# Padding the split fp32r operand tiles to a 288-column pitch, with the conv buffers and the MoE position table moved onto shared SBUF

A Trainium2 kernel in raw Bass, reviewed for correctness before it was run.

## The reference

~~~python
import jax, jax.numpy as jnp
from jax import lax
import numpy as np
D_MODEL = 1024
BATCH = 1
SEQ = 256
DEPTH = 2
DEC_BATCH = 8
DEC_SEQ = 1
PAST_LEN = 2048
PAGE_SIZE = 128
D_CONV = D_MODEL // 2
CONV_W = 3
RET_HEADS = 4
RET_DK = 128
RET_DV = 128
D_RET = RET_HEADS * RET_DK
RET_CHUNK = 128
ROPE_BASE = 10000.0
D_FF = 3584
N_EXPERTS = 8
TOP_K = 2
D_EXPERT = 3584
D_PLE = 256
EPS = 1e-6
N_IN = 3 * D_CONV + 4 * D_RET + 2 * D_MODEL
N_DENSE = (DEPTH + 1) // 2
N_MOE = DEPTH // 2
kernel_name = "hybrid_conv_retention_moe_decoder_step"
def rms_norm(x, g):
    x32 = x.astype(jnp.float32)
    y = x32 * lax.rsqrt(jnp.mean(x32 * x32, axis=-1, keepdims=True) + EPS) * g.astype(jnp.float32)
    return y.astype(x.dtype)
def rope(x, pos):
    half = x.shape[-1] // 2
    inv = ROPE_BASE ** (-jnp.arange(half, dtype=jnp.float32) / half)
    ang = pos[:, None] * inv[None, :]
    cos = jnp.cos(ang)[None, :, None, :]
    sin = jnp.sin(ang)[None, :, None, :]
    x1, x2 = x[..., :half], x[..., half:]
    return jnp.concatenate([x1 * cos - x2 * sin, x2 * cos + x1 * sin], axis=-1)
def short_conv(u, buf, w):
    T = u.shape[1]
    full = jnp.concatenate([buf.astype(u.dtype), u], axis=1)
    y = w[0] * full[:, 0:T]
    for j in range(1, CONV_W):
        y = y + w[j] * full[:, j:j + T]
    return y, full[:, T:]
def retention_chunk(q, k, v, state, log_gamma):
    L = q.shape[1]
    idx = jnp.arange(L, dtype=jnp.float32)
    diff = idx[:, None] - idx[None, :]
    mask = diff >= 0
    decay = jnp.where(mask[None], jnp.exp(jnp.where(mask, diff, 0.0)[None] * log_gamma[:, None, None]), 0.0)
    scores = jnp.einsum('blhd,bmhd->bhlm', q, k) * decay[None]
    intra = jnp.einsum('bhlm,bmhe->blhe', scores, v)
    q_dec = jnp.exp((idx + 1.0)[:, None] * log_gamma[None, :])
    inter = jnp.einsum('blhd,bhde->blhe', q, state) * q_dec[None, :, :, None]
    k_dec = jnp.exp((L - 1.0 - idx)[:, None] * log_gamma[None, :])
    new_state = jnp.exp(L * log_gamma)[None, :, None, None] * state + jnp.einsum(
        'blhd,blhe->bhde', k * k_dec[None, :, :, None], v)
    return intra + inter, new_state
def retention(q, k, v, state, log_gamma):
    b, T, h, dk = q.shape
    dv = v.shape[-1]
    chunk = RET_CHUNK if T % RET_CHUNK == 0 else T
    n = T // chunk
    if n == 1:
        return retention_chunk(q, k, v, state, log_gamma)
    to_chunks = lambda a: a.reshape(b, n, chunk, h, a.shape[-1]).transpose(1, 0, 2, 3, 4)
    def step(s, inp):
        qc, kc, vc = inp
        o, s2 = retention_chunk(qc, kc, vc, s, log_gamma)
        return s2, o
    s_final, o = lax.scan(step, state, (to_chunks(q), to_chunks(k), to_chunks(v)))
    return o.transpose(1, 0, 2, 3, 4).reshape(b, T, h, dv), s_final
def swiglu(h, w_gu, w_down):
    g, u = jnp.split(h @ w_gu, 2, axis=-1)
    return (jax.nn.silu(g) * u) @ w_down
def moe(h, w_router, w_gu, w_down):
    logits = (h @ w_router).astype(jnp.float32)
    top_v, top_i = lax.top_k(logits, TOP_K)
    top_w = jax.nn.softmax(top_v, axis=-1)
    gates = jnp.sum(jax.nn.one_hot(top_i, N_EXPERTS, dtype=jnp.float32) * top_w[..., None], axis=-2)
    gates = gates.astype(h.dtype)
    out = jnp.zeros_like(h)
    for e in range(N_EXPERTS):
        out = out + gates[:, e:e + 1] * swiglu(h, w_gu[e], w_down[e])
    return out
def mixer(xn, conv_buf, ret_state, pos, w_in, conv_w, w_conv_out, w_ret_out, w_o, log_gamma):
    b, T, _ = xn.shape
    z = xn @ w_in
    cuts = [D_CONV, 2 * D_CONV, 3 * D_CONV,
            3 * D_CONV + D_RET, 3 * D_CONV + 2 * D_RET, 3 * D_CONV + 3 * D_RET, 3 * D_CONV + 4 * D_RET,
            3 * D_CONV + 4 * D_RET + D_MODEL]
    cb, cc, ch, q, k, v, g, ga, gr = jnp.split(z, cuts, axis=-1)
    conv_out, new_buf = short_conv(cc * ch, conv_buf, conv_w)
    a = (cb * conv_out) @ w_conv_out
    q = rope(q.reshape(b, T, RET_HEADS, RET_DK).astype(jnp.float32), pos)
    k = rope(k.reshape(b, T, RET_HEADS, RET_DK).astype(jnp.float32), pos) * (RET_DK ** -0.5)
    v = v.reshape(b, T, RET_HEADS, RET_DV).astype(jnp.float32)
    o, new_state = retention(q, k, v, ret_state.astype(jnp.float32), log_gamma)
    mu = jnp.mean(o, axis=-1, keepdims=True)
    var = jnp.mean(jnp.square(o - mu), axis=-1, keepdims=True)
    o = ((o - mu) * lax.rsqrt(var + EPS)).reshape(b, T, RET_HEADS * RET_DV)
    r = (jax.nn.silu(g.astype(jnp.float32)) * o).astype(xn.dtype) @ w_ret_out
    m = jax.nn.sigmoid(ga) * a + jax.nn.sigmoid(gr) * r
    return m @ w_o, new_buf, new_state
def trunk(x, p, conv_bufs, ret_states, pos0, weights):
    (norm_mix_g, w_in, conv_w, w_conv_out, w_ret_out, w_o, norm_ffn_g,
     w_dense_gu, w_dense_down, w_router, w_exp_gu, w_exp_down,
     norm_ple_g, w_ple, w_ple_gate, norm_final_g) = weights
    b, T, D = x.shape
    pos = pos0 + jnp.arange(T, dtype=jnp.float32)
    log_gamma = jnp.log(1.0 - 2.0 ** (-5.0 - jnp.arange(RET_HEADS, dtype=jnp.float32)))
    new_bufs, new_states = [], []
    for i in range(DEPTH):
        mix, nb, ns = mixer(rms_norm(x, norm_mix_g[i]), conv_bufs[i], ret_states[i], pos,
                            w_in[i], conv_w[i], w_conv_out[i], w_ret_out[i], w_o[i], log_gamma)
        new_bufs.append(nb)
        new_states.append(ns)
        x = x + mix
        hn = rms_norm(x, norm_ffn_g[i])
        if i % 2 == 0:
            f = swiglu(hn, w_dense_gu[i // 2], w_dense_down[i // 2])
        else:
            f = moe(hn.reshape(b * T, D), w_router[i // 2], w_exp_gu[i // 2],
                    w_exp_down[i // 2]).reshape(b, T, D)
        x = x + f
        gate = jax.nn.sigmoid(rms_norm(x, norm_ple_g[i]) @ w_ple_gate[i])
        x = x + gate * (p[i] @ w_ple[i])
    return rms_norm(x, norm_final_g), jnp.stack(new_bufs), jnp.stack(new_states)
def setup_inputs(seed: int = 0) -> dict:
    key = jax.random.key(seed)
    ks = jax.random.split(key, 32)
    f32 = jnp.float32
    nrm = lambda k, shape, scale: jax.random.normal(k, shape, f32) * scale
    gain = lambda k, shape: 1.0 + 0.02 * jax.random.normal(k, shape, f32)
    return {
        "x_prompt": nrm(ks[0], (BATCH, SEQ, D_MODEL), 1.0),
        "x_sample": nrm(ks[1], (DEC_BATCH, DEC_SEQ, D_MODEL), 1.0),
        "state_conv": nrm(ks[2], (DEPTH, DEC_BATCH, CONV_W - 1, D_CONV), 1.0),
        "state_ret": nrm(ks[3], (DEPTH, DEC_BATCH, RET_HEADS, RET_DK, RET_DV), 0.1),
        "p_prompt": nrm(ks[4], (DEPTH, BATCH, SEQ, D_PLE), 1.0),
        "p_sample": nrm(ks[5], (DEPTH, DEC_BATCH, DEC_SEQ, D_PLE), 1.0),
        "norm_mix_g": gain(ks[6], (DEPTH, D_MODEL)),
        "w_in": nrm(ks[7], (DEPTH, D_MODEL, N_IN), D_MODEL ** -0.5),
        "conv_w": nrm(ks[8], (DEPTH, CONV_W, D_CONV), CONV_W ** -0.5),
        "w_conv_out": nrm(ks[9], (DEPTH, D_CONV, D_MODEL), D_CONV ** -0.5),
        "w_ret_out": nrm(ks[10], (DEPTH, RET_HEADS * RET_DV, D_MODEL), (RET_HEADS * RET_DV) ** -0.5),
        "w_o": nrm(ks[11], (DEPTH, D_MODEL, D_MODEL), D_MODEL ** -0.5),
        "norm_ffn_g": gain(ks[12], (DEPTH, D_MODEL)),
        "w_dense_gu": nrm(ks[13], (N_DENSE, D_MODEL, 2 * D_FF), D_MODEL ** -0.5),
        "w_dense_down": nrm(ks[14], (N_DENSE, D_FF, D_MODEL), D_FF ** -0.5),
        "w_router": nrm(ks[15], (N_MOE, D_MODEL, N_EXPERTS), D_MODEL ** -0.5),
        "w_exp_gu": nrm(ks[16], (N_MOE, N_EXPERTS, D_MODEL, 2 * D_EXPERT), D_MODEL ** -0.5),
        "w_exp_down": nrm(ks[17], (N_MOE, N_EXPERTS, D_EXPERT, D_MODEL), D_EXPERT ** -0.5),
        "norm_ple_g": gain(ks[18], (DEPTH, D_MODEL)),
        "w_ple": nrm(ks[19], (DEPTH, D_PLE, D_MODEL), D_PLE ** -0.5),
        "w_ple_gate": nrm(ks[20], (DEPTH, D_MODEL, D_MODEL), D_MODEL ** -0.5),
        "norm_final_g": gain(ks[21], (D_MODEL,)),
    }
def reference(x_prompt, x_sample, state_conv, state_ret, p_prompt, p_sample,
              norm_mix_g, w_in, conv_w, w_conv_out, w_ret_out, w_o, norm_ffn_g,
              w_dense_gu, w_dense_down, w_router, w_exp_gu, w_exp_down,
              norm_ple_g, w_ple, w_ple_gate, norm_final_g):
    weights = (norm_mix_g, w_in, conv_w, w_conv_out, w_ret_out, w_o, norm_ffn_g,
               w_dense_gu, w_dense_down, w_router, w_exp_gu, w_exp_down,
               norm_ple_g, w_ple, w_ple_gate, norm_final_g)
    b = x_prompt.shape[0]
    zero_conv = jnp.zeros((DEPTH, b, CONV_W - 1, D_CONV), x_prompt.dtype)
    zero_ret = jnp.zeros((DEPTH, b, RET_HEADS, RET_DK, RET_DV), jnp.float32)
    y_prompt, conv_prompt, ret_prompt = trunk(x_prompt, p_prompt, zero_conv, zero_ret, 0.0, weights)
    y_sample, conv_sample, ret_sample = trunk(x_sample, p_sample, state_conv, state_ret,
                                              float(PAST_LEN), weights)
    return (y_prompt, y_sample, conv_prompt, ret_prompt, conv_sample, ret_sample)
_drawn_inputs = setup_inputs
def setup_inputs(seed=0):
    import zlib
    import numpy as np
    out = dict(_drawn_inputs(seed))
    spreads = {}
    factors = {'norm_ple_g': 5.186, 'norm_final_g': 2.73}
    for name, (base, spread) in spreads.items():
        noise = np.random.default_rng([zlib.crc32(name.encode()), seed]).standard_normal(out[name].shape)
        drawn = base * np.exp(spread * noise) if base else spread * noise
        out[name] = __import__('jax').numpy.asarray(drawn.astype(out[name].dtype))
    for name, factor in factors.items():
        out[name] = (out[name] * factor).astype(out[name].dtype)
    return out
~~~

## The kernel before

This version passed the check below.

Parts that the change does not touch are left out, as marked.

~~~python
import numpy as np
import concourse.bass as bass
from concourse import mybir
from contextlib import ExitStack
D = 1024
SEQ = 256
NB = 8
T = SEQ + NB
KT = D // 128
DC = 512
NH = 4
DK = 128
DR = NH * DK
DFF = 3584
NE = 8
DEPTH = 2
CW = 3
EPS = 1e-6
PAST = 2048
TT = 88
CH = 2048
RAW, CAST = 6, 3
AHEAD = 2
RING = 3
C_ID, C_ONE, C_CENT = 0, 128, 256
C_COS, C_SIN = 384, 384 + T
C_DEC = C_SIN + T
C_KD = C_DEC + NH * SEQ
C_EYE24 = C_KD + NH * 2
C_M1, C_M2 = C_EYE24 + 8, C_EYE24 + 9
C_IOTA = C_EYE24 + 10
C_TRI = C_IOTA + 128
C_ROW = C_TRI + TT
C_SLOT = C_ROW + 3
NCONST = C_SLOT + 1
GAMMA = [1.0 - 2.0 ** (-5.0 - h) for h in range(NH)]
def constants():
# ... lines 38 to 42 left out
    inv = (10000.0 ** (-np.arange(half) / half)).astype(np.float32)
    pos = np.concatenate([np.arange(SEQ), np.full(NB, PAST)]).astype(np.float32)
    ang = (pos[None, :] * inv[:, None]).astype(np.float32).astype(np.float64)
    c[:half, C_COS:C_COS + T] = np.cos(ang)
# ... lines 47 to 49 left out
    m = np.arange(128)[:, None]
    l = np.arange(SEQ)[None, :]
    s = DK ** -0.5
    for h in range(NH):
        lg = float(np.log(np.float32(GAMMA[h])))
        d = np.where(l >= m, np.exp(np.maximum(l - m, 0) * lg), 0.0) * s
        c[:, C_DEC + h * SEQ:C_DEC + (h + 1) * SEQ] = d
        for i in range(2):
            c[:, C_KD + 2 * h + i] = np.exp((SEQ - 1 - 128 * i - m[:, 0]) * lg) * s
    c[:24, C_EYE24:C_EYE24 + 8] = np.tile(np.eye(8), (3, 1))
    c[8:16, C_M1] = 1.0
# ... lines 61 to 78 left out
CB = chunk_bases()
MOE_CHUNKS = 42
MOE_TURNS = MOE_CHUNKS // RAW
SLOTS = 10
ITEMS = 3 * NE
# ... lines 84 to 95 left out
TB = tile_bases()
NORM_OF = {("in", 0): 0, ("ffn", 0): 1, ("ple", 0): 2, ("in", 1): 3, ("ffn", 1): 4, ("ple", 1): 5}
GAIN = {0: 0, 3: 8, 1: 16, 4: 24, 2: 32, 5: 40, 6: 48}
CONVW = 56
def program(nc, A, O):
    F32, F32R, I32, U32 = mybir.dt.float32, mybir.dt.float32r, mybir.dt.int32, mybir.dt.uint32
    ALU, ACT = mybir.AluOpType, mybir.ActivationFunctionType
    ds = bass.ds
    es = ExitStack()
    with es:
        def sb(name, shape, dt=F32):
            return es.enter_context(nc.sbuf_tensor(name, shape, dt))
        def sem(name):
            return es.enter_context(nc.semaphore(name))
        raw = sb("raw", [128, RAW, CH])
        whi = sb("whi", [128, CAST, CH], F32R)
        wlo = sb("wlo", [128, CAST, CH], F32R)
        x = sb("x", [128, KT, T])
        xh = sb("xh", [128, KT * T], F32R)
        xl = sb("xl", [128, KT * T], F32R)
        con = sb("con", [128, NCONST])
        idr = sb("idr", [128, 128], F32R)
        vec = sb("vec", [128, 80])
        cst = sb("cst", [128, DEPTH, 4, 16])
        ph = sb("ph", [128, 4, T], F32R)
        pl = sb("pl", [128, 4, T], F32R)
        ub = sb("ub", [128, 4, 2 + SEQ])
        us = sb("us", [128, 4, NB])
        cbt = sb("cbt", [128, 4, 18])
        rstd = sb("rstd", [128, T])
        sq = sb("sq", [128, T])
        sacc = sb("sacc", [128, T])
        FR = 28 * T
        fr_at = nc.sbuf_usable_end - FR * 4
        fr_at -= fr_at % 32
        fr = nc.alloc_sbuf_tensor_at("fr", [128, FR], F32R, offset=fr_at)
        scr = nc.alloc_sbuf_tensor_at("scr", [128, 20 * T], F32, offset=fr_at + 8 * T * 4)
        pg_ = nc.alloc_sbuf_tensor_at("pg_", [128, 8 * T], F32, offset=fr_at)
        z_at = fr_at - FR * 4
        z_at -= z_at % 32
        z = nc.alloc_sbuf_tensor_at("z", [128, FR], F32, offset=z_at)
        p2 = nc.alloc_sbuf_tensor_at("p2", [128, 16 * T], F32R, offset=z_at)
        PS = es.enter_context(nc.psum_tensor("PS", [128, 8, 512], F32))
        ident = con[:, C_ID:C_ID + 128]
        ones = con[:, C_ONE:C_ONE + 128]
        centre = con[:, C_CENT:C_CENT + 128]
        cos = con[:, C_COS:C_COS + T]
        sin = con[:, C_SIN:C_SIN + T]
        dec = con[:, C_DEC:C_DEC + NH * SEQ].rearrange("p (h l) -> p h l", h=NH)
        kd = con[:, C_KD:C_KD + 8]
        eye24 = con[0:24, C_EYE24:C_EYE24 + 8]
        m1, m2 = con[0:24, C_M1:C_M1 + 1], con[0:24, C_M2:C_M2 + 1]
        iota = con[0:TT, C_IOTA:C_IOTA + 128]
        iota8 = con[0:TT, C_IOTA:C_IOTA + 8]
        tri = con[0:TT, C_TRI:C_TRI + TT]
        row1 = con[0:TT, C_ROW:C_ROW + 3]
        slot1 = con[:, C_SLOT:C_SLOT + 1]
        zt = z[:, :].rearrange("p (t c) -> p t c", c=T)
        frt = fr[:, :].rearrange("p (t c) -> p t c", c=T)
        xht = xh[:, :].rearrange("p (t c) -> p t c", c=T)
        xlt = xl[:, :].rearrange("p (t c) -> p t c", c=T)
        p2t = p2[:, :].rearrange("p (t c) -> p t c", c=T)
        ph2t, pl2t = p2t[:, 0:8, :], p2t[:, 8:16, :]
        pgt = pg_[:, :].rearrange("p (t c) -> p t c", c=T)
        def pg_tile(l, j):
            return pgt[:, j, :] if l == 0 else zt[:, 8 + j, :]
        xtok = z[:, 0:3 * D].rearrange("p (t f) -> p t f", t=3)
        ptok = scr[0:TT, 0:3 * 512].rearrange("p (t f) -> p t f", t=3)
        vrow = z[0:56, 4608:4736]
        wrow = z[0:24, 5760:5888]
        crow = z[0:16, 4736:4736 + 1024].rearrange("p (l f) -> p l f", l=DEPTH)
        CBt, CCt, CHt = zt[:, 0:4, :], zt[:, 4:8, :], zt[:, 8:12, :]
        Qt, Kt, Vt, Gt = zt[:, 12:16, :], zt[:, 16:20, :], zt[:, 20:24, :], zt[:, 24:28, :]
        rtmp = scr[:, 0:4 * T].rearrange("p (h t) -> p h t", h=4)
        ktok, vtok = scr[:, 0:256], scr[:, 256:512]
        sc = scr[:, 512:896]
        vd = fr[0:24, 8 * T + 896:8 * T + 1920].rearrange("p (b e) -> p b e", b=8)
        kraw = scr[0:24, 896:1024]
        kst = fr[0:24, 8 * T + 1920:8 * T + 2048]
        kst128 = fr[:, 8 * T + 1920:8 * T + 2048]
        vd128 = fr[:, 8 * T + 896:8 * T + 1920].rearrange("p (b e) -> p b e", b=8)
        kv128 = fr[:, 8 * T + 896:8 * T + 2048]
        St = [scr[:, 2112 + 1024 * i:3136 + 1024 * i] for i in range(2)]
        so = scr[:, 4160:4672].rearrange("p (h e) -> p h e", h=4)
        cout = scr[0:18, 4672:5184]
        diag = scr[0:TT, 1056:2112].rearrange("p (n c) -> p n c", c=TT)
        frs = sb("frs", [128, 3, 3])
        FIN_AT = (0, 128, T - 128)
        FIN_BANK = ((3, 4), (5, 6), (7, 0))
        LAST_BANK = (5, 6, 2, 3, 4, 5, 6, 2)
        PG_BANK = (0, 1, 2, 4, 5, 6, 1, 2)
        PW1 = TB[1]["pw"]
        PW_BANK = ((PW1 - 3) % RING, (PW1 - 2) % RING)
        TOKL_BANK = (5, 6, (PW1 - 1) % RING)
        TOKENS = [(t, h) for h in range(2) for t in range(3)]
        def pw_bank(p):
            return PW_BANK[(p - PW1) % 2] if PW1 <= p < PW1 + 8 else p % RING
        def bank_of(p):
            j = p - TB[1]["pg"]
            return PG_BANK[j] if 0 <= j < 8 else p % RING
        gstat = scr[0:TT, 5184:5208].rearrange("p (a n) -> p a n", a=2)
        htok_h = fr[0:TT, 0:3072].rearrange("p (t f) -> p t f", t=3)
        htok_l = fr[0:TT, 3072:6144].rearrange("p (t f) -> p t f", t=3)
        actT_h, actT_l = fr[:, 6144:6656], fr[:, 6656:7168]
        gx = z[:, 3072:3072 + D]
        hsum = scr[0:TT, 960:960 + 3 * D].rearrange("p (t f) -> p t f", t=3)
        NROW = 3 * TT + 128
        hrow = nc.dram_tensor("normed_rows", (3 * TT, D), F32, kind="Internal").ap()
        yrow = nc.dram_tensor("expert_rows", (NROW, D), F32, kind="Internal").ap()
        ys = z[:, 4096:4096 + D]
        gh, gl = xh[:, 0:D], xl[:, 0:D]
        yh, yl = xh[:, D:2 * D], xl[:, D:2 * D]
        sel = ph[0:TT, 0:2, :].rearrange("p a t -> p (a t)")[:, 0:384].rearrange("p (i s) -> p i s", i=3)
        selT = pl[:, 0, :]
        sgm, aam = z[:, 0:512], z[:, 512:1024]
        wrr = sb("wrr", [128, 64])
        rt = z[0:TT, 1600:2200]
        wr2 = sb("wr2", [128, 128], F32R)
        wrh, wrl = wr2[:, 0:64], wr2[:, 64:128]
        vst = wr2[0:24, :]
        lgT = z[0:NE, 2400:2400 + T]
        posm = sb("posm", [TT, 3, ITEMS + 1])
        rg = sb("rg", [TT, 3, 2 + ITEMS])
        srs = sb("srs", [128, 1])
        passes = sb("passes", [1, 2], I32)
        gidx = sb("gidx", [128, 1], U32)
        sidx = sb("sidx", [128, 1], U32)
        gone = sb("gone", [128, 1])
        idx = nc.alloc_sbuf_tensor_at("idx", [TT, 3, 8], U32, offset=z_at + 1904 * 4)
        raw_landed = [sem(f"raw_landed{i}") for i in range(RAW)]
        hi_done, lo_done, chunk_begun = sem("hi_done"), sem("lo_done"), sem("chunk_begun")
# ... lines 227 to 229 left out
        tile_ready, tile_taken = sem("tile_ready"), sem("tile_taken")
        idr_done, pad_done = sem("idr_done"), sem("pad_done")
        p_hi = sem("p_hi")
        x_ready, xh_ready, xl_ready = sem("x_ready"), sem("xh_ready"), sem("xl_ready")
        pool_chain, dve_chain = sem("pool_chain"), sem("dve_chain")
        sq_ready, stat_ready, root_ready, rstd_ready = (sem("sq_ready"), sem("stat_ready"),
                                                        sem("root_ready"), sem("rstd_ready"))
        u_ready, y_conv, a32, a_hi, a_lo = (sem("u_ready"), sem("y_conv"), sem("a32"), sem("a_hi"),
                                            sem("a_lo"))
        cbt_ready, cbT_ready, cout_ready, cout_sent = (sem("cbt_ready"), sem("cbT_ready"),
# ... lines 240 to 250 left out
        var_ready, groot_ready, diag_ready, rsb_ready = (
            sem("var_ready"), sem("groot_ready"), sem("diag_ready"), sem("rsb_ready"))
        gsilu_ready, r32, r_hi, r_lo = sem("gsilu_ready"), sem("r32"), sem("r_hi"), sem("r_lo")
        gsig, a_gated, m32, m_hi, m_lo = sem("gsig"), sem("a_gated"), sem("m32"), sem("m_hi"), sem("m_lo")
        f_silu, f_act, f_hi, f_lo = sem("f_silu"), sem("f_act"), sem("f_hi"), sem("f_lo")
# ... lines 256 to 290 left out
        SQR = {0: 0, 3: 8, 5: 16, 6: 24}
        scrt = scr[:, :].rearrange("p (t c) -> p t c", c=T)
        def sq_tile(norm, j):
            return (pgt if norm in (0, 5) else scrt)[:, j, :]
# ... lines 295 to 306 left out
        IN_BANK = {TB[0]["in"] + 3: 4, TB[0]["in"] + 4: 5, TB[0]["in"] + 5: 6}
# ... lines 308 to 311 left out
        FREE_AFTER = {PG0 + 3 + i: None for i in range(4)}
# ... lines 313 to 317 left out
        def turn_of(norm):
            return norm if norm < 4 else norm - 1
        assert nc.sbuf_base <= z_at, (nc.sbuf_base, z_at)
        block = es.enter_context(nc.Block())
        def ple_loads(sp, load, rows, l, turns):
# ... lines 323 to 359 left out
        def _(sp):
# ... lines 361 to 368 left out
            xs = A["x_sample"].rearrange("b t f -> (b t) f")
            sp.dma_start(xtok[0:NB, 2, :], xs).then_inc(in_x, 16)
            sp.dma_start(xtok[:, 0:2, 0:512], xp.rearrange("(i p) f -> p i f", p=128)[:, :, 0:512]).then_inc(in_x, 16)
            sp.dma_start(xtok[:, 0:2, 512:1024],
# ... lines 373 to 447 left out
        def _(pool):
# ... lines 449 to 474 left out
                    first = sq_tile(norm, 0) if j == 1 else sacc[:, :]
                    ins = pool.tensor_tensor(sacc[:, :], first, sq_tile(norm, j), ALU.add)
                    if j == tiles - 1:
                        ins.then_inc(sq_ready, 1)
                        pool.wait_ge(sq_ready, norm + 1)
                    else:
                        link(ins)
            pp = A["p_prompt"].rearrange("l b t f -> (b t) l f")
            ps_ = A["p_sample"].rearrange("l b t f -> (b t) l f")
            pool.memset(ub[:, :, 0:2], 0.0).then_inc(pad_done, 1)
            pool.wait_ge(pad_done, 1)
            sums(0)
            for i in range(2):
                pool.dma_start(ptok[:, i, :].rearrange("p (l f) -> p l f", l=2), pp[TT * i:TT * i + TT]).then_inc(in_p, 16)
            pool.dma_start(ptok[0:80, 2, :].rearrange("p (l f) -> p l f", l=2), pp[2 * TT:SEQ]).then_inc(in_p, 16)
            pool.dma_start(ptok[80:88, 2, :].rearrange("p (l f) -> p l f", l=2), ps_).then_inc(in_p, 16)
            pool.dma_start(wrr[:, :].rearrange("p (k n) -> p k n", n=NE), A["w_router"][0].rearrange("(k p) n -> p k n", p=128)).then_inc(in_wr, 16)
            for l in range(DEPTH):
                t = TB[l]
                if l > 0:
# ... lines 495 to 501 left out
                        pool.wait_ge(bank3_ready, 6 * l + h + 1 if h >= 2 else 6 * l - 6 + h + 5)
                    pool.dma_start(St[r % 2].rearrange("p (b e) -> p b e", b=8),
                                   A["state_ret"][l, :, h, :, :].rearrange("b d e -> d b e")).then_inc(s_in[r % 2], 16)
                load_state(0)
                load_state(1)
                pool.wait_ge(tile_taken, t["in"] + 12)
                if l > 0:
                    pool.wait_ge(y_conv, l)
                    pool.wait_ge(cbt_ready, l)
                pool.tensor_tensor(ub[:, :, 2:2 + SEQ], CCt[:, :, 0:SEQ], CHt[:, :, 0:SEQ], ALU.mult).then_inc(u_ready, 1)
                pool.tensor_tensor(us[:, :, :], CCt[:, :, SEQ:T], CHt[:, :, SEQ:T], ALU.mult).then_inc(u_ready, 1)
                pool.wait_ge(u_ready, 2 * l + 2)
                if l > 0:
                    pool.wait_ge(cbT_ready, l)
                new = cbt[:, :, 2:18].rearrange("p k (b w) -> p k b w", w=2)
                old = cst[:, l, :, :].rearrange("p k (b w) -> p k b w", w=2)
                pool.tensor_copy(cbt[:, :, 0:2], ub[:, :, SEQ:SEQ + 2]).then_inc(pad_done, 1)
                pool.tensor_copy(new[:, :, :, 0], old[:, :, :, 1]).then_inc(pad_done, 1)
                pool.tensor_copy(new[:, :, :, 1], us[:, :, :]).then_inc(pad_done, 1)
                pool.wait_ge(pad_done, 1 + 3 * (l + 1))
                pool.nop().then_inc(cbt_ready, 1)
                pool.wait_ge(y_conv, l + 1)
                pool.tensor_tensor(CHt, CBt, CCt, ALU.mult).then_inc(a32, 1)
                pool.wait_ge(rope_ready, 2 * l + 2)
                pool.wait_ge(tile_taken, t["in"] + 24)
                for n, X in enumerate((Kt, Vt)):
                    pool.tensor_copy(sq[:, 96 * n:96 * n + 96].rearrange("p (h c b) -> p h c b", h=NH, c=3),
                                     X[:, :, SEQ:T].unsqueeze(2).to_broadcast([128, NH, 3, NB])).then_inc(kv_rows, 1)
                pool.wait_ge(p_ready, 1)
                pool.memset(kv128.bitcast(F32), 0.0).then_inc(kv_zero, 1)
                pool.wait_ge(cout_ready, l + 1)
                pool.dma_start(O["conv_prompt"][l, 0, :, :], cout[0:2, :]).then_inc(cout_sent, 16)
# ... lines 534 to 543 left out
                pool.wait_ge(oc_ready, l + 1)
                pool.tensor_tensor(rtmp, Qt, Qt, ALU.mult).then_inc(osq_ready, 1)
                pool.wait_ge(gsilu_ready, l + 1)
                pool.tensor_tensor(Qt, Qt, Gt, ALU.mult).then_inc(og_ready, 1)
                pool.wait_ge(a_gated, 8 * (l + 1))
                for j in range(KT):
# ... lines 550 to 560 left out
            for n, (tile, h) in enumerate(TOKENS):
                cols = slice(512 * h, 512 * h + 512)
                pool.wait_ge(chunk_begun, CB[1]["ffn"] + 2 + 3 * n)
                pool.tensor_tensor(hsum[:, tile, cols], htok_h[:, tile, cols].bitcast(F32),
                                   htok_l[:, tile, cols].bitcast(F32), ALU.add).then_inc(hsum_done, 1)
            pool.wait_ge(hsum_done, len(TOKENS))
            pool.dma_start(hrow.rearrange("(t p) f -> p t f", p=TT), hsum).then_inc(hrow_out, 16)
            pool.wait_ge(hrow_out, 16)
            def fetch_rows(it):
# ... lines 570 to 581 left out
            pool.wait_ge(yrow_out, 64)
            most = pool.value_load(passes[0:1, 1:2], min_val=NE - 2, max_val=ITEMS - 2)
            with pool.Fori(0, most) as before:
                fetch_rows(before + 1)
# ... lines 586 to 589 left out
            for i in range(3):
                pool.dma_start(hsum[:, i, :], yrow[TT * i:TT * i + TT, :]).then_inc(acc_in, 16)
                pool.wait_ge(acc_in, 16 * i + 16)
            sums(5)
# ... lines 594 to 598 left out
        def dense_act(act, cast, root, split_x):
# ... lines 600 to 606 left out
            def hi(q, pos, turns=0):
                act.wait_ge(f_act, 1 + q + 3 * turns)
                dst = frt[:, ds(turns * 6 + 2 * pos, 2), :]
                nc.scalar.activation(dst, ffn_tiles(q)[2], ACT.Copy).then_inc(f_hi, 1)
            for hf in range(2):
# ... lines 612 to 676 left out
        def moe_act(act, cast, root, split_x, square, take_pw):
# ... lines 678 to 761 left out
            n = act.value_load(passes[0:1, 0:1], min_val=1, max_val=3)
            most = act.value_load(passes[0:1, 1:2], min_val=NE - 2, max_val=ITEMS - 2)
            last = most + 1
            for s in range(1, 4):
# ... lines 766 to 795 left out
        def _(act):
# ... lines 797 to 801 left out
            def split_x(norm, tiles=range(KT)):
                for j in tiles:
                    act.wait_ge(*x_at(norm, j))
                    nc.scalar.activation((ph2t if norm == 2 else xht)[:, j, :], x[:, j, :], ACT.Copy,
                                         scale=vec[:, GAIN[norm] + j:GAIN[norm] + j + 1]).then_inc(xh_ready, 1)
            def square(norm, j):
# ... lines 808 to 835 left out
            for l in range(DEPTH):
# ... lines 837 to 840 left out
                    cast(b["in"] + 1 + AHEAD)
                root(mixn)
                for i in range(1, 14):
                    if l > 0 or i > 1:
                        cast(b["in"] + i + AHEAD)
                    if l == 0 and i == 5:
                        act.wait_ge(p_ready, 1)
                        nc.scalar.activation(ph[:, :, :], PS[:, 4:8, 0:T], ACT.Copy).then_inc(p_hi, 1)
                act.wait_ge(a32, l + 1)
                nc.scalar.activation(fr[:, 0:4 * T], CHt, ACT.Copy).then_inc(a_hi, 1)
                act.wait_ge(cbT_ready, l + 1)
                if l > 0:
                    act.wait_ge(cout_sent, 32 * l)
                    act.wait_ge(so_sent, 16 * l)
                nc.scalar.activation(cout, PS[0:18, 7, 0:512], ACT.Copy).then_inc(cout_ready, 1)
                def sigmoids(s):
                    for n in (2 * s - 4, 2 * s - 3):
                        act.wait_ge(tile_taken, t["gate"] + n + 1)
                        g = gate_tile(n)
                        nc.scalar.activation(g, g, ACT.Sigmoid).then_inc(gsig, 1)
                for s in range(SLOTS):
                    if s < NH:
# ... lines 863 to 867 left out
                        if s == 0:
                            act.wait_ge(kv_zero, l + 1)
                        nc.scalar.activation(kst, PS[0:24, 3, 256:384], ACT.Copy, scale=m1).then_inc(ktok_ready, 1)
                        nc.scalar.activation(kraw, PS[0:24, 3, 256:384], ACT.Copy).then_inc(kraw_ready, 1)
                    if 2 <= s < NH + 2:
                        act.wait_ge(bank3_ready, 6 * l + s + 1)
                        nc.scalar.activation(Qt[:, s - 2, SEQ:T], PS[:, 3, 384:384 + NB], ACT.Copy).then_inc(os_taken, 1)
                    if 1 <= s < NH + 1:
                        act.wait_ge(o_ready, 4 * l + s)
                        nc.scalar.activation(so[:, s - 1, :], PS[:, 5, 384:512], ACT.Copy).then_inc(so_ready, 1)
                        nc.scalar.activation(Qt[:, s - 1, 0:SEQ], PS[:, 5, 0:SEQ], ACT.Copy).then_inc(o_taken, 1)
                    if s == 6:
                        act.wait_ge(cent_ready, l + 1)
                        nc.scalar.activation(Qt, PS[:, 4:8, 0:T], ACT.Copy).then_inc(oc_ready, 1)
                    if s == 7:
                        act.wait_ge(var_ready, l + 1)
# ... lines 884 to 890 left out
                            p = t["conv"] + j
                            act.wait_ge(tile_ready, p + 1)
                            nc.scalar.activation(zt[:, j, :], PS[:, p % RING, 0:T], ACT.Copy).then_inc(tile_taken, 1)
                    if s > 2:
                        sigmoids(s - 1)
                    if s == 4:
                        nc.scalar.activation(Gt, Gt, ACT.Silu).then_inc(gsilu_ready, 1)
                    if s == 8:
                        act.wait_ge(r32, l + 1)
                        nc.scalar.activation(fr[:, 0:4 * T], Qt, ACT.Copy).then_inc(r_hi, 1)
                sigmoids(9)
                for i in range(2):
                    act.wait_ge(s_sent[i], 32 * (l + 1))
                act.wait_ge(so_sent, 16 * (l + 1))
                act.wait_ge(cout_sent, 32 * (l + 1))
                def m_round(j):
                    act.wait_ge(m32, 8 * l + j + 1)
                    nc.scalar.activation(frt[:, 8 + j, :], zt[:, j, :], ACT.Copy).then_inc(m_hi, 1)
                def take_pw(j):
                    p = t["pw"] + j
# ... lines 911 to 945 left out
            act.wait_ge(out_right, 3)
            act.dma_start(O["y_sample"][:, 0, :], xtok[128 - NB:128, 2, :]).then_inc(out_sent, 16)
        def dense_dve(dve, v, cast, recip, take, split_x):
            b, t = CB[0], TB[0]
# ... lines 950 to 968 left out
            def rest(q, pos, turns=0):
                ab = ffn_tiles(q)[2]
                dve.wait_ge(f_act, q + 1 + 3 * turns)
                dve.wait_ge(f_hi, q + 1 + 3 * turns)
                v.tensor_tensor(frt[:, ds(turns * 6 + 14 + 2 * pos, 2), :], ab,
                                frt[:, ds(turns * 6 + 2 * pos, 2), :].bitcast(F32), ALU.subtract).then_inc(f_lo, 1)
            for hf in range(2):
                c0, t0 = b["ffn"] + 22 * hf, t[f"gu{hf}"]
# ... lines 977 to 1037 left out
        def moe_dve(dve, v, cast, recip, take, split_x, link, n_chain, newton):
# ... lines 1039 to 1081 left out
            dve.wait_ge(rank_ready, 1)
            link(v.tensor_scalar(posm[:, :, 0:NE], PS[0:TT, 7, 32:56].rearrange("p (t e) -> p t e", t=3),
                                 10000.0, None, ALU.add))
            link(v.tensor_tensor(posm[:, :, 0:NE], posm[:, :, 0:NE], mask, ALU.mult))
            link(v.tensor_scalar(posm[:, :, 0:NE], posm[:, :, 0:NE], -10000.0, None, ALU.add))
            def select(it):
                for i in range(3):
                    v.tensor_scalar(sel[:, i, :], iota, posm[:, i, it if isinstance(it, slice) else ds(it, 1)],
                                    None, ALU.is_equal).then_inc(sel_ready, 1)
            select(slice(0, 1))
# ... lines 1092 to 1104 left out
            for ps in range(1, 3):
                v.tensor_scalar(posm[:, :, NE * ps:NE * ps + NE], posm[:, :, 0:NE], -128.0 * ps, None,
                                ALU.add).then_inc(dve_chain, 1)
            v.tensor_scalar(posm[:, :, ITEMS:ITEMS + 1], posm[:, :, 0:1], -384.0, None, ALU.add).then_inc(dve_chain, 1)
            n_chain[0] += 5
            def gathered():
# ... lines 1111 to 1233 left out
            n = dve.value_load(passes[0:1, 0:1], min_val=1, max_val=3)
            most = dve.value_load(passes[0:1, 1:2], min_val=NE - 2, max_val=ITEMS - 2)
            last = most + 1
            dve.wait_ge(slot_rs, 1)
# ... lines 1238 to 1257 left out
        def _(dve):
# ... lines 1259 to 1268 left out
            def split_x(n8, norm, j):
                dve.wait_ge(xh_ready, n8 + j + 1)
                hi, lo = (ph2t, pl2t) if norm == 2 else (xht, xlt)
                v.scalar_tensor_tensor(lo[:, j, :], x[:, j, :], vec[:, GAIN[norm] + j:GAIN[norm] + j + 1],
                                       hi[:, j, :].bitcast(F32), ALU.mult, ALU.subtract).then_inc(xl_ready, 1)
# ... lines 1274 to 1307 left out
            n_chain[0] += 1
            v.tensor_copy(cst[:, :, :, :].rearrange("p l k c -> p (l k c)"), PS[:, 9 % RING, 0:128]).then_inc(tile_taken, 1)
            dve.wait_ge(half_hi, 1)
            cast(0)
# ... lines 1312 to 1318 left out
            for l in range(DEPTH):
# ... lines 1320 to 1333 left out
                def rope(X, half, n):
# ... lines 1335 to 1340 left out
                    else:
                        link(v.tensor_tensor(X, X, cos.unsqueeze(1).to_broadcast([128, 4, T]), ALU.mult))
                        v.tensor_tensor(X, X, rtmp, ALU.add).then_inc(rope_ready, 1)
                        dve.wait_ge(rope_ready, n)
                old = cst[:, l, :, :].rearrange("p k (b w) -> p k b w", w=2)
                def conv(tap):
                    for j in range(4):
                        w = vec[:, CONVW + 12 * l + 4 * tap + j:CONVW + 12 * l + 4 * tap + j + 1]
                        yp, ys = CCt[:, j, 0:SEQ], CCt[:, j, SEQ:T]
                        if tap == 2:
                            v.tensor_scalar(yp, ub[:, j, 2:2 + SEQ], w, None, ALU.mult).then_inc(dve_chain, 1)
                            ins = v.tensor_scalar(ys, us[:, j, :], w, None, ALU.mult)
                        else:
                            v.scalar_tensor_tensor(yp, ub[:, j, tap:tap + SEQ], w, yp, ALU.mult, ALU.add).then_inc(dve_chain, 1)
                            ins = v.scalar_tensor_tensor(ys, old[:, j, :, tap], w, ys, ALU.mult, ALU.add)
                        n_chain[0] += 2
                        ins.then_inc(dve_chain, 1)
                    dve.wait_ge(dve_chain, n_chain[0])
                for i in range(14):
                    w_in(i)
                    if i in (6, 7, 8):
                        if i == 6:
                            dve.wait_ge(u_ready, 2 * l + 2)
                        conv(8 - i)
                        if i == 8:
                            dve.nop().then_inc(y_conv, 1)
                    elif i in (9, 10):
                        if l == 0 and i == 9:
                            dve.wait_ge(in_con, 16)
                        rope(Qt, i - 9, 2 * l + 1)
                    elif i in (11, 12):
                        rope(Kt, i - 11, 2 * l + 2)
                dve.wait_ge(a_hi, l + 1)
                v.tensor_tensor(fr[:, 4 * T:8 * T].rearrange("p (k t) -> p k t", k=4), CHt,
                                frt[:, 0:4, :].bitcast(F32), ALU.subtract).then_inc(a_lo, 1)
                def gated(s):
                    for n in (2 * s - 4, 2 * s - 3):
                        dve.wait_ge(gsig, 16 * l + n + 1)
                        v.tensor_tensor(zt[:, n, :], zt[:, n, :], gate_tile(n), ALU.mult).then_inc(a_gated, 1)
                for s in range(SLOTS):
                    if 1 <= s < NH + 1:
                        r = 4 * l + s - 1
                        def state(hf):
                            dve.wait_ge(kv_outer, 2 * r + hf + 1)
                            S = St[r % 2][:, 512 * hf:512 * hf + 512]
# ... lines 1386 to 1389 left out
                    if s < NH:
# ... lines 1391 to 1394 left out
                        dve.wait_ge(kraw_ready, 4 * l + s + 1)
                        v.tensor_tensor(kst, kraw, kst.bitcast(F32), ALU.subtract).then_inc(kst_ready, 1)
                        dve.wait_ge(vst_ready, 8 * l + 2 * s + 1)
                        v.scalar_tensor_tensor(vst, PS[0:24, 6, 256:384], float(DK ** -0.5), vst.bitcast(F32),
                                               ALU.mult, ALU.subtract).then_inc(vst_ready, 1)
                        dve.wait_ge(vst_ready, 8 * l + 2 * s + 2)
                        dve.wait_ge(kst_ready, 4 * l + s + 1)
                        v.tensor_tensor(vd, vst.bitcast(F32).unsqueeze(1).to_broadcast([24, 8, 128]),
                                        eye24.unsqueeze(2).to_broadcast([24, 8, 128]), ALU.mult).then_inc(vtok_ready, 1)
                        dve.wait_ge(score_ready, 4 * l + s + 1)
# ... lines 1405 to 1415 left out
                    if s == 8:
                        dve.wait_ge(rsb_ready, l + 1)
                        dve.wait_ge(og_ready, l + 1)
                        v.tensor_tensor(Qt, Qt, PS[:, 4:8, 0:T], ALU.mult).then_inc(r32, 1)
                    cast(slot_chunk(b, s) + AHEAD)
                    if 3 <= s < 7:
                        gated(s - 1)
                    if s == 0:
                        dve.wait_ge(a32, l + 1)
                    if s == 9:
                        dve.wait_ge(r32, l + 1)
                        dve.wait_ge(r_hi, l + 1)
                        v.tensor_tensor(fr[:, 4 * T:8 * T].rearrange("p (k t) -> p k t", k=4), Qt,
                                        frt[:, 0:4, :].bitcast(F32), ALU.subtract).then_inc(r_lo, 1)
                    if s == 2:
                        dve.wait_ge(tile_taken, t["gate"])
                    if s >= 2:
                        for n in (2 * s - 4, 2 * s - 3):
                            take(t["gate"] + n, gate_tile(n), rstd[:, :])
                def m_rest(j):
                    dve.wait_ge(m_hi, 8 * l + j + 1)
                    v.tensor_tensor(frt[:, 16 + j, :], zt[:, j, :], frt[:, 8 + j, :].bitcast(F32),
                                    ALU.subtract).then_inc(m_lo, 1)
                dve.wait_ge(a_gated, 8 * (l + 1))
# ... lines 1440 to 1489 left out
        def ple_pe(pe, chunk, stat, l, turns=0):
            b, t = CB[l], TB[l]
            for i in range(4):
                ah, al = (ph2t, pl2t) if l == 0 else (xht, xlt)
                chunk(b["pg"] + i, t["pg"] + 2 * i, 8, 2, ah, al, turns=turns,
                      each=(x_split({0: 16, 1: 40}[l]) if i == 0 else None))
        def moe_pe(pe, ready, three, tiles_hi, tile_lo, stat):
            mm = nc.tensor.matmul
            b = CB[1]["ffn"]
            PWC = CB[1]["pw"]
# ... lines 1500 to 1515 left out
            def token_hi(n):
                if n > 1:
                    pe.wait_ge(tokh_done, n - 1)
                token(xht, 3 + n % 2, n).then_inc(tokh_ready, 1)
            def token_lo(n):
                if n > 2:
                    pe.wait_ge(tokl_done, n - 2)
                elif n == 2:
                    pe.wait_ge(tile_taken, PW1)
                token(xlt, TOKL_BANK[n % 3], n).then_inc(tokl_ready, 1)
            pe.wait_ge(idr_done, 1)
            pw_tile(0)
# ... lines 1528 to 1536 left out
            for k in range(KT):
                pe.wait_ge(xl_ready, 32 + k + 1)
                ins = three(PS[0:NE, 7, 0:T], wrh[:, 8 * k:8 * k + 8], wrl[:, 8 * k:8 * k + 8],
                            xht[:, k, :], xlt[:, k, :], k == 0, k == KT - 1)
            ins.then_inc(lgT_ready, 1)
            token_hi(3)
# ... lines 1543 to 1627 left out
            def row_sums(tiles):
                pe.wait_ge(acc_in, 48)
                for j in tiles:
                    if j >= 2:
                        pe.wait_ge(acc_added, j - 1)
                    for i in range(3):
                        ins = nc.tensor.transpose(PS[:, 5 + j % 2, TT * i:TT * i + TT],
                                                  hsum[:, i, 128 * j:128 * j + 128], con[0:TT, C_ID:C_ID + TT])
                    ins.then_inc(accT_ready, 1)
            def scatter(tiles):
# ... lines 1638 to 1643 left out
            def table(it):
                for i in range(3):
                    ins = mm(PS[:, 7, 0:2 + ITEMS], sel[:, i, :].bitcast(F32), rg[:, i, :], start=i == 0, stop=i == 2)
                ins.then_inc(table_ready, 1)
            def turn_sel(it):
# ... lines 1649 to 1711 left out
            n = pe.value_load(passes[0:1, 0:1], min_val=1, max_val=3)
            most = pe.value_load(passes[0:1, 1:2], min_val=NE - 2, max_val=ITEMS - 2)
            last = most + 1
            pe.wait_ge(gl_done, 2)
# ... lines 1716 to 1768 left out
        def _(pe):
# ... lines 1770 to 1785 left out
            def chunk(c, p, nk, nt, ah, al, turns=0, turns12=0, each=None, norm=None, at_tile=0, at_k=None):
                ready(c, turns)
                W = nt * 128
# ... lines 1789 to 1911 left out
            for j in range(KT):
# ... lines 1913 to 1917 left out
                nc.tensor.transpose(out[:, SEQ:T], xtok[0:NB, 2, 128 * j:128 * j + 128],
                                    con[0:NB, C_ID:C_ID + NB]).then_inc(tile_ready, 1)
            pe.wait_ge(in_crow, 32)
            free(9)
# ... lines 1922 to 1927 left out
            for l in range(DEPTH):
# ... lines 1929 to 1955 left out
                for s in range(SLOTS):
# ... lines 1957 to 1993 left out
                    if s < NH:
# ... lines 1995 to 1997 left out
                        mm(PS[:, 4, 0:256], Kt[:, s, 0:128], Qt[:, s, 0:256], start=True, stop=True)
                        mm(PS[:, 4, 256:384], Kt[:, s, 128:256], Qt[:, s, 128:256], start=True, stop=True).then_inc(score_ready, 1)
                    if s == 6:
                        pe.wait_ge(os_taken, 4 * l + 4)
# ... lines 2002 to 2066 left out
_INS = ["x_prompt", "x_sample", "state_conv", "state_ret", "p_prompt", "p_sample", "norm_mix_g", "w_in",
        "conv_w", "w_conv_out", "w_ret_out", "w_o", "norm_ffn_g", "w_dense_gu", "w_dense_down",
        "w_router", "w_exp_gu", "w_exp_down", "norm_ple_g", "w_ple", "w_ple_gate", "norm_final_g"]
_OUTS = [("y_prompt", (1, SEQ, D)), ("y_sample", (NB, 1, D)), ("conv_prompt", (DEPTH, 1, CW - 1, DC)),
         ("ret_prompt", (DEPTH, 1, NH, DK, DK)), ("conv_sample", (DEPTH, NB, CW - 1, DC)),
         ("ret_sample", (DEPTH, NB, NH, DK, DK))]
def kernel(**inputs):
# ... lines 2074 to 2079 left out
    for name, a in given.items():
        arrays[f"in_{name}"] = a
        A[name] = nc.dram_tensor(f"in_{name}", a.shape, mybir.dt.from_np(a.dtype), kind="ExternalInput").ap()
    for name, shape in _OUTS:
        O[name] = nc.dram_tensor(f"out_{name}", shape, mybir.dt.float32, kind="ExternalOutput").ap()
# ... lines 2085 to 2088 left out
~~~

## The change

Each 264-column tile of the hi/lo matmul operands (`xh`, `xl`, `fr`, `p2`) is stored at a pitch of `TP = 288`. `fr` and `p2` are placed at 128 modulo 256, so every tile begins at a regular alignment. To pay for the padding, the conv inputs `ub` and `us` move onto the first four `fr` tiles, and `posm` moves onto `cst`, which is dead by the time of the MoE. The zero pad of `ub` is written again in each layer, and the vector engine waits for it. Flat uses of `fr` become `frt` slices, and `hsum` is rebased so that it stays over `htok_l`.

~~~diff
--- before.py
+++ after.py
@@ -17,8 +17,9 @@
 CW = 3
 EPS = 1e-6
 PAST = 2048
 TT = 88
+TP = 288
 CH = 2048
 RAW, CAST = 6, 3
 AHEAD = 2
 RING = 3
@@ -110,32 +111,33 @@
         raw = sb("raw", [128, RAW, CH])
         whi = sb("whi", [128, CAST, CH], F32R)
         wlo = sb("wlo", [128, CAST, CH], F32R)
         x = sb("x", [128, KT, T])
-        xh = sb("xh", [128, KT * T], F32R)
-        xl = sb("xl", [128, KT * T], F32R)
+        xh = sb("xh", [128, KT * TP], F32R)
+        xl = sb("xl", [128, KT * TP], F32R)
         con = sb("con", [128, NCONST])
         idr = sb("idr", [128, 128], F32R)
         vec = sb("vec", [128, 80])
         cst = sb("cst", [128, DEPTH, 4, 16])
         ph = sb("ph", [128, 4, T], F32R)
         pl = sb("pl", [128, 4, T], F32R)
-        ub = sb("ub", [128, 4, 2 + SEQ])
-        us = sb("us", [128, 4, NB])
         cbt = sb("cbt", [128, 4, 18])
         rstd = sb("rstd", [128, T])
         sq = sb("sq", [128, T])
         sacc = sb("sacc", [128, T])
-        FR = 28 * T
+        FR = 28 * TP
         fr_at = nc.sbuf_usable_end - FR * 4
-        fr_at -= fr_at % 32
+        fr_at -= (fr_at - 128) % 256
         fr = nc.alloc_sbuf_tensor_at("fr", [128, FR], F32R, offset=fr_at)
-        scr = nc.alloc_sbuf_tensor_at("scr", [128, 20 * T], F32, offset=fr_at + 8 * T * 4)
+        scr = nc.alloc_sbuf_tensor_at("scr", [128, 20 * T], F32, offset=fr_at + 8 * TP * 4)
+        ub = nc.alloc_sbuf_tensor_at("ub", [128, 4, 2 + SEQ], F32, offset=fr_at)
+        us = nc.alloc_sbuf_tensor_at("us", [128, 4, NB], F32, offset=fr_at + 4 * (2 + SEQ) * 4)
         pg_ = nc.alloc_sbuf_tensor_at("pg_", [128, 8 * T], F32, offset=fr_at)
-        z_at = fr_at - FR * 4
+        z_at = fr_at - 28 * T * 4
         z_at -= z_at % 32
-        z = nc.alloc_sbuf_tensor_at("z", [128, FR], F32, offset=z_at)
-        p2 = nc.alloc_sbuf_tensor_at("p2", [128, 16 * T], F32R, offset=z_at)
+        z = nc.alloc_sbuf_tensor_at("z", [128, 28 * T], F32, offset=z_at)
+        p2_at = z_at + (128 - z_at) % 256
+        p2 = nc.alloc_sbuf_tensor_at("p2", [128, 16 * TP], F32R, offset=p2_at)
         PS = es.enter_context(nc.psum_tensor("PS", [128, 8, 512], F32))
         ident = con[:, C_ID:C_ID + 128]
         ones = con[:, C_ONE:C_ONE + 128]
         centre = con[:, C_CENT:C_CENT + 128]
@@ -150,12 +152,12 @@
         tri = con[0:TT, C_TRI:C_TRI + TT]
         row1 = con[0:TT, C_ROW:C_ROW + 3]
         slot1 = con[:, C_SLOT:C_SLOT + 1]
         zt = z[:, :].rearrange("p (t c) -> p t c", c=T)
-        frt = fr[:, :].rearrange("p (t c) -> p t c", c=T)
-        xht = xh[:, :].rearrange("p (t c) -> p t c", c=T)
-        xlt = xl[:, :].rearrange("p (t c) -> p t c", c=T)
-        p2t = p2[:, :].rearrange("p (t c) -> p t c", c=T)
+        frt = fr[:, :].rearrange("p (t c) -> p t c", c=TP)[:, :, 0:T]
+        xht = xh[:, :].rearrange("p (t c) -> p t c", c=TP)[:, :, 0:T]
+        xlt = xl[:, :].rearrange("p (t c) -> p t c", c=TP)[:, :, 0:T]
+        p2t = p2[:, :].rearrange("p (t c) -> p t c", c=TP)[:, :, 0:T]
         ph2t, pl2t = p2t[:, 0:8, :], p2t[:, 8:16, :]
         pgt = pg_[:, :].rearrange("p (t c) -> p t c", c=T)
         def pg_tile(l, j):
             return pgt[:, j, :] if l == 0 else zt[:, 8 + j, :]
@@ -168,14 +170,14 @@
         Qt, Kt, Vt, Gt = zt[:, 12:16, :], zt[:, 16:20, :], zt[:, 20:24, :], zt[:, 24:28, :]
         rtmp = scr[:, 0:4 * T].rearrange("p (h t) -> p h t", h=4)
         ktok, vtok = scr[:, 0:256], scr[:, 256:512]
         sc = scr[:, 512:896]
-        vd = fr[0:24, 8 * T + 896:8 * T + 1920].rearrange("p (b e) -> p b e", b=8)
+        vd = fr[0:24, 8 * TP + 896:8 * TP + 1920].rearrange("p (b e) -> p b e", b=8)
         kraw = scr[0:24, 896:1024]
-        kst = fr[0:24, 8 * T + 1920:8 * T + 2048]
-        kst128 = fr[:, 8 * T + 1920:8 * T + 2048]
-        vd128 = fr[:, 8 * T + 896:8 * T + 1920].rearrange("p (b e) -> p b e", b=8)
-        kv128 = fr[:, 8 * T + 896:8 * T + 2048]
+        kst = fr[0:24, 8 * TP + 1920:8 * TP + 2048]
+        kst128 = fr[:, 8 * TP + 1920:8 * TP + 2048]
+        vd128 = fr[:, 8 * TP + 896:8 * TP + 1920].rearrange("p (b e) -> p b e", b=8)
+        kv128 = fr[:, 8 * TP + 896:8 * TP + 2048]
         St = [scr[:, 2112 + 1024 * i:3136 + 1024 * i] for i in range(2)]
         so = scr[:, 4160:4672].rearrange("p (h e) -> p h e", h=4)
         cout = scr[0:18, 4672:5184]
         diag = scr[0:TT, 1056:2112].rearrange("p (n c) -> p n c", c=TT)
@@ -197,9 +199,9 @@
         htok_h = fr[0:TT, 0:3072].rearrange("p (t f) -> p t f", t=3)
         htok_l = fr[0:TT, 3072:6144].rearrange("p (t f) -> p t f", t=3)
         actT_h, actT_l = fr[:, 6144:6656], fr[:, 6656:7168]
         gx = z[:, 3072:3072 + D]
-        hsum = scr[0:TT, 960:960 + 3 * D].rearrange("p (t f) -> p t f", t=3)
+        hsum = scr[0:TT, 3072 - 8 * TP:6144 - 8 * TP].rearrange("p (t f) -> p t f", t=3)
         NROW = 3 * TT + 128
         hrow = nc.dram_tensor("normed_rows", (3 * TT, D), F32, kind="Internal").ap()
         yrow = nc.dram_tensor("expert_rows", (NROW, D), F32, kind="Internal").ap()
         ys = z[:, 4096:4096 + D]
@@ -213,9 +215,9 @@
         wr2 = sb("wr2", [128, 128], F32R)
         wrh, wrl = wr2[:, 0:64], wr2[:, 64:128]
         vst = wr2[0:24, :]
         lgT = z[0:NE, 2400:2400 + T]
-        posm = sb("posm", [TT, 3, ITEMS + 1])
+        posm = cst[0:TT].rearrange("p l k c -> p (l k c)")[:, 0:3 * (ITEMS + 1)].rearrange("p (t e) -> p t e", t=3)
         rg = sb("rg", [TT, 3, 2 + ITEMS])
         srs = sb("srs", [128, 1])
         passes = sb("passes", [1, 2], I32)
         gidx = sb("gidx", [128, 1], U32)
@@ -480,10 +482,8 @@
                     else:
                         link(ins)
             pp = A["p_prompt"].rearrange("l b t f -> (b t) l f")
             ps_ = A["p_sample"].rearrange("l b t f -> (b t) l f")
-            pool.memset(ub[:, :, 0:2], 0.0).then_inc(pad_done, 1)
-            pool.wait_ge(pad_done, 1)
             sums(0)
             for i in range(2):
                 pool.dma_start(ptok[:, i, :].rearrange("p (l f) -> p l f", l=2), pp[TT * i:TT * i + TT]).then_inc(in_p, 16)
             pool.dma_start(ptok[0:80, 2, :].rearrange("p (l f) -> p l f", l=2), pp[2 * TT:SEQ]).then_inc(in_p, 16)
@@ -507,8 +507,9 @@
                 pool.wait_ge(tile_taken, t["in"] + 12)
                 if l > 0:
                     pool.wait_ge(y_conv, l)
                     pool.wait_ge(cbt_ready, l)
+                pool.memset(ub[:, :, 0:2], 0.0).then_inc(pad_done, 1)
                 pool.tensor_tensor(ub[:, :, 2:2 + SEQ], CCt[:, :, 0:SEQ], CHt[:, :, 0:SEQ], ALU.mult).then_inc(u_ready, 1)
                 pool.tensor_tensor(us[:, :, :], CCt[:, :, SEQ:T], CHt[:, :, SEQ:T], ALU.mult).then_inc(u_ready, 1)
                 pool.wait_ge(u_ready, 2 * l + 2)
                 if l > 0:
@@ -517,9 +518,9 @@
                 old = cst[:, l, :, :].rearrange("p k (b w) -> p k b w", w=2)
                 pool.tensor_copy(cbt[:, :, 0:2], ub[:, :, SEQ:SEQ + 2]).then_inc(pad_done, 1)
                 pool.tensor_copy(new[:, :, :, 0], old[:, :, :, 1]).then_inc(pad_done, 1)
                 pool.tensor_copy(new[:, :, :, 1], us[:, :, :]).then_inc(pad_done, 1)
-                pool.wait_ge(pad_done, 1 + 3 * (l + 1))
+                pool.wait_ge(pad_done, 4 * (l + 1))
                 pool.nop().then_inc(cbt_ready, 1)
                 pool.wait_ge(y_conv, l + 1)
                 pool.tensor_tensor(CHt, CBt, CCt, ALU.mult).then_inc(a32, 1)
                 pool.wait_ge(rope_ready, 2 * l + 2)
@@ -846,9 +847,9 @@
                     if l == 0 and i == 5:
                         act.wait_ge(p_ready, 1)
                         nc.scalar.activation(ph[:, :, :], PS[:, 4:8, 0:T], ACT.Copy).then_inc(p_hi, 1)
                 act.wait_ge(a32, l + 1)
-                nc.scalar.activation(fr[:, 0:4 * T], CHt, ACT.Copy).then_inc(a_hi, 1)
+                nc.scalar.activation(frt[:, 0:4, :], CHt, ACT.Copy).then_inc(a_hi, 1)
                 act.wait_ge(cbT_ready, l + 1)
                 if l > 0:
                     act.wait_ge(cout_sent, 32 * l)
                     act.wait_ge(so_sent, 16 * l)
@@ -896,9 +897,9 @@
                     if s == 4:
                         nc.scalar.activation(Gt, Gt, ACT.Silu).then_inc(gsilu_ready, 1)
                     if s == 8:
                         act.wait_ge(r32, l + 1)
-                        nc.scalar.activation(fr[:, 0:4 * T], Qt, ACT.Copy).then_inc(r_hi, 1)
+                        nc.scalar.activation(frt[:, 0:4, :], Qt, ACT.Copy).then_inc(r_hi, 1)
                 sigmoids(9)
                 for i in range(2):
                     act.wait_ge(s_sent[i], 32 * (l + 1))
                 act.wait_ge(so_sent, 16 * (l + 1))
@@ -1359,8 +1360,9 @@
                 for i in range(14):
                     w_in(i)
                     if i in (6, 7, 8):
                         if i == 6:
+                            dve.wait_ge(pad_done, 4 * l + 1)
                             dve.wait_ge(u_ready, 2 * l + 2)
                         conv(8 - i)
                         if i == 8:
                             dve.nop().then_inc(y_conv, 1)
@@ -1370,9 +1372,9 @@
                         rope(Qt, i - 9, 2 * l + 1)
                     elif i in (11, 12):
                         rope(Kt, i - 11, 2 * l + 2)
                 dve.wait_ge(a_hi, l + 1)
-                v.tensor_tensor(fr[:, 4 * T:8 * T].rearrange("p (k t) -> p k t", k=4), CHt,
+                v.tensor_tensor(frt[:, 4:8, :], CHt,
                                 frt[:, 0:4, :].bitcast(F32), ALU.subtract).then_inc(a_lo, 1)
                 def gated(s):
                     for n in (2 * s - 4, 2 * s - 3):
                         dve.wait_ge(gsig, 16 * l + n + 1)
@@ -1424,9 +1426,9 @@
                         dve.wait_ge(a32, l + 1)
                     if s == 9:
                         dve.wait_ge(r32, l + 1)
                         dve.wait_ge(r_hi, l + 1)
-                        v.tensor_tensor(fr[:, 4 * T:8 * T].rearrange("p (k t) -> p k t", k=4), Qt,
+                        v.tensor_tensor(frt[:, 4:8, :], Qt,
                                         frt[:, 0:4, :].bitcast(F32), ALU.subtract).then_inc(r_lo, 1)
                     if s == 2:
                         dve.wait_ge(tile_taken, t["gate"])
                     if s >= 2:
~~~

## The check

The check is the build for the chip, then a run in the instruction-level simulator with its race detector on. The run must end, and the outputs must be finite and agree with the reference within bounds. The ways it can end:

A. it passes
B. a data race: two accesses to the same memory (SBUF, PSUM or DRAM) that nothing orders, a PSUM bank conflict among them
C. a semaphore race: a wait that different increments can meet, or an increment or clear that is not ordered with a wait and can change what the wait sees
D. deadlock or hang: instructions wait on each other for ever, whether the build finds the cycle, the simulator stops, or the run times out
E. NaN or inf turns up in an output or on the way
F. wrong values: finite, but they differ from the reference by more than the check allows
G. a read of memory that was never written or still holds another tile's data, or an access out of bounds
H. the build refuses the kernel: no space, an operand or instruction that the hardware rules do not allow, or a check of the builder such as low-precision accumulation
I. the chip stops the program with an error

## The review, before the run

**`ub`/`us` over `fr` (highest risk).** They take 1032 + 32 = 1064 floats from `fr_at`, inside `frt` tiles 0..3 (0..1151) and under `pgt`.

- Layer 0: the earlier tenant is the norm-0 squares. The old early memset would have collided with those squares; it now sits after `sums(0)` and after `tile_taken, t["in"] + 12`.
- Layer 1: the earlier tenant is `pg_tile(0, j)`. Twelve layer-1 input tiles cannot be taken until every x tile holds its PLE update, because each matmul accumulates over all eight k. Layer-0 conv reads are covered by `pool.wait_ge(y_conv, l)`.
- Next writer: the scalar engine's `frt[:, 0:4, :]` waits for `a32`. The pool engine issues that increment after its `pad_done` wait (its reads of `ub` and `us`) and after `y_conv, l + 1` (the vector engine's reads). Ordered.
- `a_lo` in tiles 4..7 ends at float 2280, below `scr` at 2304.

**`pad_done` counts.** Each layer adds one memset and three copies.

- Totals are 4 and 8, matching `pool.wait_ge(pad_done, 4 * (l + 1))`.
- The vector engine waits for `4 * l + 1`, that is 1 and 5, and the memset is the first increment of each layer. All increments come from one in-order queue, the same pattern as `xh_ready`.
- There is no cycle: the pool engine needs 12 taken tiles, and the vector engine passes them before its wait at `i == 6`.

**`posm` over `cst`.** It needs 3·25 = 75 of 128 floats, and both are F32.

- The last conv reads of `cst` are the vector engine's own, closed by `dve_chain`.
- The pool engine's read of `old` is covered by `pad_done`, then `a32`, which the vector engine waits for at `s == 0`. The MoE comes later.

**`scr` against `fr`.** `scr` begins at 2304, so `m_hi` tiles cover `scr` 0..2280 and `m_lo` tiles cover 2304..4584. They now reach into `St` and `so` differently.

- The scalar engine waits for `s_sent`, `so_sent` and `cout_sent` before `m_round`, and `m_rest` waits for `m_hi`. All safe.
- FFN tiles over `cout` and `gstat` come later still.
- `vd`, `kst` and `kv128` keep their `scr` offsets (896..2048).
- `hsum` is at 3072 − 2304 = 768, so its `fr` offset is 3072 as before, in place over `htok_l`.

**`p2` over `z` (least trust).** `z_at` is 0 modulo 256, so `p2_at` is 32 floats in. The last used float is 32 + 15·288 + 263 = 4615, so `p2` now reaches z tiles 16 and 17.

- FFN activations there are consumed before any final x tile exists.
- Layer-0 gates are in `pgt`.
- The layer-0 PLE products must lie elsewhere; that line is not shown. In layer 1 they must survive `ys` (4096..5119), which points to tiles 20..27. `vrow` is used only at the start.

**`xh`/`xl`.** `gh` and `yh` use floats 0..2047 of 2304. `gh` stays inside tiles 0..3, and `sel` depends on router logits that read all k.

**Space.** The base falls by at least 4128 + 128 + 300 − 1536 = 3020 bytes. `z_at` falls by 2688 plus at most 255 for alignment, so `assert nc.sbuf_base <= z_at` still holds if it held before.

**Uninitialised reads.** Every operand view is cut with `[:, :, 0:T]`, so the 24 pad columns are never read. Flat views (`htok_h`, `actT_h`, `gh`) read only what they wrote.

**Shapes.** The new outputs `frt[:, 0:4, :]` and `frt[:, 4:8, :]` are [128, 4, 264], like `CHt` and `Qt`. The same-size `bitcast(F32)` keeps unit inner step. `ds` indexes the tile dimension with the new stride.

**Numerics.** The arithmetic is unchanged.

Chances: A 86, B 5, C 1, D 1, E 1, F 2, G 1, H 3, I 0.
Forecast: A.

## The result

The version failed with a data race.

~~~text
RaceCondition: Single-core race (core 0)
WRITE(xh) without proper synchronization with prior op READ(xh) which is PE instruction #9950, but this WRITE is only synchronized with PE instructions through #9949.
Prior Instruction I-12985 :  PE Matmult wait:S[moe_done]>=3 out=[dt.float32@PS_set+1024:[[4096, 128], [1, 264]]] in=[dt.float32r@pl_set:[[1056, 128], [1, 264]], dt.float32r@xh_set+1920:[[2304, 128], [1, 128]]] start_tensor_calc=True stop_tensor_calc=False tile_size=(128, 128) tile_position=(0, 0) 
Current Instruction I-2898 : ACT Activation wait:S[moe_done]>=7 out=[dt.float32r@xh_set+1728:[[2304, 128], [1, 264]]] in=[dt.float32@x_set+1584:[[2112, 128], [1, 264]], 0, dt.float32@vec_set+46:[[80, 128], [1, 1]], 0] func=ActivationFunctionType.Copy  update:S[xh_ready]++1
~~~

## The repair

A later version passed the same check. Against the failing version:

~~~diff
--- before.py
+++ after.py
@@ -200,19 +200,19 @@
         htok_l = fr[0:TT, 3072:6144].rearrange("p (t f) -> p t f", t=3)
         actT_h, actT_l = fr[:, 6144:6656], fr[:, 6656:7168]
         gx = z[:, 3072:3072 + D]
         hsum = scr[0:TT, 3072 - 8 * TP:6144 - 8 * TP].rearrange("p (t f) -> p t f", t=3)
         NROW = 3 * TT + 128
         hrow = nc.dram_tensor("normed_rows", (3 * TT, D), F32, kind="Internal").ap()
         yrow = nc.dram_tensor("expert_rows", (NROW, D), F32, kind="Internal").ap()
         ys = z[:, 4096:4096 + D]
         gh, gl = xh[:, 0:D], xl[:, 0:D]
-        yh, yl = xh[:, D:2 * D], xl[:, D:2 * D]
+        yh, yl = xh[:, KT * TP - D:], xl[:, KT * TP - D:]
         sel = ph[0:TT, 0:2, :].rearrange("p a t -> p (a t)")[:, 0:384].rearrange("p (i s) -> p i s", i=3)
         selT = pl[:, 0, :]
         sgm, aam = z[:, 0:512], z[:, 512:1024]
         wrr = sb("wrr", [128, 64])
         rt = z[0:TT, 1600:2200]
         wr2 = sb("wr2", [128, 128], F32R)
         wrh, wrl = wr2[:, 0:64], wr2[:, 64:128]
         vst = wr2[0:24, :]
         lgT = z[0:NE, 2400:2400 + T]
~~~

## Why

**The fault.** The split tiles of `xh` moved to a pitch of 288 with `xht = xh[:, :].rearrange("p (t c) -> p t c", c=TP)[:, :, 0:T]`. The other tenant of the same buffer stayed where it was: `yh, yl = xh[:, D:2 * D], xl[:, D:2 * D]`. The ordering between the two had depended on where tile edges fell against the 128-column blocks of `yh`.

**Decoding the message.** Offsets count elements.

- The read starts at 1920 = 1024 + 7·128 and is 128 wide. It is block 7 of `yh` (1920..2047), used as a matmul's stationary operand with `pl` (home of `selT`) moving.
- Its output, `PS_set+1024`, is bank 2. `LAST_BANK` gives bank 2 to entries 2 and 7, which agrees with the matmul's wait for `moe_done` ≥ 3: block 7 reuses the bank of block 2.
- The write starts at 1728 = 6·288 and covers 1728..1991. Its input `x_set+1584` is 6·264 and its scale `vec_set+46` is `GAIN[5]` + 6. So it is `split_x(5)` on tile 6, and its wait is `moe_done` ≥ 7.

**Order of events.** The value 7 shows that x tile 6 has received its MoE rows. That implies PE has finished blocks 0 to 6, which fits "only synchronized with PE instructions through #9949". Instruction #9950 is the first matmul of block 7. Nothing makes the scalar engine wait for it, and the two share columns 1920..1991, 72 of them.

**Why only tile 6.** The wait for tile j covers blocks up to j. The value 7 for tile 6 is printed; the same rule for the other tiles is inferred. Last `yh` block that each tile overlaps:

| Tile | Pitch 264 | Pitch 288 | Repaired |
|---|---|---|---|
| 3 | 0 | 0 | none |
| 4 | 2 | 3 | 1 |
| 5 | 4 | 5 | 3 |
| 6 | 6 | 7 | 5 |
| 7 | 7 | 7 | 7 |

At pitch 264, tile 6 ended at 1847 and block 7 began at 1920, so the old layout was safe, though tile 6 already reached block 6, the last one its wait covers. At pitch 288 tile 6 is the one row that breaks the rule, and it is the one reported.

**The repair.** `yh, yl = xh[:, KT * TP - D:], xl[:, KT * TP - D:]` moves both views to 1280..2303. Block b then covers 1280 + 128b to 1407 + 128b. Tile 6 (1728..1991) touches blocks 3 to 5, and tile 7 (2016..2279) touches 5 to 7. By the same rule every overlap is now covered by waits already in the code, so this is a cure by geometry and does not merely silence the checker. The views still fit in 2304 columns and stay clear of `gh` (0..1023). The repair has no other effective line.

**What the evidence leaves open.** The run stopped at `xh`. The vector engine's `split_x` for `xl` itself waits only for `xh_ready`, which inherits the same `moe_done` value, so `yl` block 7 may have the same gap; the code around its calls is left out and no report on it is printed. The bodies of `scatter` and `x_at` are left out, so their behaviour is taken from the waits in the message.

## On a chip

It could: the page "Trainium Architecture — The Big Picture" of the Trainium skill says engines run in parallel and that unsynchronised access to the same memory is a real hazard. If the scalar engine wrote tile 6 before PE read block 7, 72 of the 128 stationary columns would hold gain-scaled x values of tile 6 and x tile 7 would receive wrong sums. By the code PE can start block 7 well before the write's longer chain of waits is met, so the bad order may be rare; nothing shown ran on a chip.

## The review in hindsight

The step that went wrong is "`gh` and `yh` use floats 0..2047 of 2304." It checked only that the views fit in the buffer. It worked out which tiles `gh` covers and stopped there; `yh` was never mapped onto the tiles, although its bounds, like those of `gh`, stayed fixed while the tiles under it moved. The unspoken assumption was that the ordering between reads of `yh` and the norm-5 split did not depend on the pitch.

Three printed lines invited the check. `yh, yl = xh[:, D:2 * D]` sits inside the buffer whose pitch changed. `split_x` rewrites that buffer tile by tile behind `act.wait_ge(*x_at(norm, j))`. `LAST_BANK` has eight entries, which points to work done one 128-row tile at a time. Dividing tile 6 (1728..1991) by the blocks from 1024 gives blocks 5 to 7, and a wait on x tile 6 need not cover block 7.

The review did this kind of arithmetic for `fr`, `scr` and `p2`, and gave least trust to `p2`. Case B received 5 in 100.

## What to carry to other kernels

When a tile pitch changes, list every other view of that buffer, the ones with untouched lines included, and recompute which of its pieces each tile overlaps. Fitting in the buffer is not enough. Where writes go tile by tile behind per-tile waits, tabulate for each tile the last overlapping reader and compare it with the reader that the wait covers. A layout that passed may have had little slack: here one tile out of eight crossed the line.
